# A change to a kernel

A Trainium2 kernel in raw Bass. Each change is traced through the code before it is run; then its result is given, and at the end why.

## The inputs

From the reference program:

~~~python
D_MODEL = 1024
BATCH = 1
SEQ = 256
DEPTH = 1
NORM_EPS = 1e-6
GDN_HEADS = 4
GDN_HEAD_DIM = 128
GDN_WIDTH = GDN_HEADS * GDN_HEAD_DIM
GDN_CONV = 4
GDN_CHUNK = 64
NSA_HEADS = 8
NSA_KV_GROUPS = 2
NSA_GROUP_HEADS = NSA_HEADS // NSA_KV_GROUPS
NSA_HEAD_DIM = 64
NSA_WIDTH = NSA_HEADS * NSA_HEAD_DIM
NSA_KV_WIDTH = NSA_KV_GROUPS * NSA_HEAD_DIM
CMP_BLOCK = 32
CMP_STRIDE = 16
CMP_HIDDEN = 128
SEL_BLOCK = 64
SEL_COUNT = 16
WINDOW = 512
Q_BLOCK = 128
ROPE_THETA = 500000.0
ROPE_DIM = NSA_HEAD_DIM // 4
FORCED_SCORE = 1000.0
NEG_INF = -1e30
FFN_HIDDEN = -(-8 * D_MODEL // (3 * 256)) * 256
IN_SIZES = (3 * GDN_WIDTH, GDN_WIDTH, GDN_HEADS, GDN_HEADS,
            NSA_WIDTH, NSA_KV_WIDTH, NSA_KV_WIDTH, NSA_KV_WIDTH, NSA_KV_WIDTH, NSA_KV_WIDTH, NSA_KV_WIDTH,
            3 * NSA_HEADS, D_MODEL, D_MODEL)
IN_WIDTH = 4 * GDN_WIDTH + 2 * GDN_HEADS + NSA_WIDTH + 6 * NSA_KV_WIDTH + 3 * NSA_HEADS + 2 * D_MODEL
D_MIX = D_MODEL
HEAD_DIM = 64
TOP_K = 2
def setup_inputs(seed=0):
    out = dict(first_inputs(seed))
    for name, value in second_inputs(seed + 1).items():
        if name != "x":
            out[name + "_2"] = value
    return out
def setup_inputs(seed=0):
    import zlib
    import numpy as np
    out = dict(_drawn_inputs(seed))
    spreads = {}
    factors = {'cmp_pos_k': 8.0,
     'cmp_pos_v': 5.399,
     'f_b_in_2': 2.828,
     'f_freq_2': 3.152,
     'norm2_g_2': 3.166,
     'b_group_2': 5.32,
     'b_router_2': 6.145,
     'final_g_2': 2.954}
    for name, (base, spread) in spreads.items():
        noise = np.random.default_rng([zlib.crc32(name.encode()), seed]).standard_normal(out[name].shape)
        drawn = base * np.exp(spread * noise) if base else spread * noise
        out[name] = jnp.asarray(drawn.astype(out[name].dtype))
    for name, factor in factors.items():
        out[name] = (out[name] * factor).astype(out[name].dtype)
    return out
~~~

## The kernel

This version passes the check below. Parts that the changes do not touch are left out, as marked.

~~~python
from contextlib import ExitStack
import concourse.bass as bass
from concourse import mybir
F32 = mybir.dt.float32
I32 = mybir.dt.int32
ALU = mybir.AluOpType
ACT = mybir.ActivationFunctionType
AX_X = mybir.AxisListType.X
P = 128
T = 256
NB = T // P
D = 1024
KT = D // P
H_GDN, DH_GDN = 4, 128
CHUNK = 64
# ... lines 16 to 19 left out
NSA_H, NSA_G, NSA_D = 8, 2, 64
NSA_R = NSA_H // NSA_G
ROPE_HALF = NSA_D // 8
N_HEADS64 = NSA_H + 6 * NSA_G
CMP_BLOCK, CMP_STRIDE = 32, 16
N_CMP = (T - CMP_BLOCK) // CMP_STRIDE + 1
# ... lines 26 to 40 left out
BANK = 512
# ... lines 42 to 46 left out
IDENT, ONES, RANK, CUM, STRICT, LEVEL0 = range(6)
N_LEVEL = 6
DFT_C, DFT_S, CAUSAL, SAME = range(LEVEL0 + N_LEVEL, LEVEL0 + N_LEVEL + 4)
N_SQ = SAME + 1
# ... lines 51 to 61 left out
C_SUM = C_BLK + NSA_H
C_EPS = C_SUM + 2 * NSA_G * N_CMP
C_FIN = C_EPS + 1
C_PICK = C_FIN + KT
N_COLS = C_PICK + N_GRP + N_EXP
R_ALOG, R_DT, R_ONORM = 0, 4, 8
R_FIN1 = R_ONORM + DH_GDN
R_FIN2 = R_FIN1 + D
R_BIAS = R_FIN2 + D
R_IOTA = R_BIAS + N_GRP + N_EXP
# ... lines 72 to 81 stand in the diff
    "ffn_tensor": [("qkv_projected", 2), ("block_made", 35), ("projected", 10), ("plain_made", 2), ("product_made", 7 * (N_FC - 1)), ("down_made", N_FC - 1), ("last_product", 7)],
    "ffn_vector": [("h_sums_ready", 1), ("gated_ready", N_FC), ("low_banks_read", 1)],
    "sums_vector": [("in_sums_ready", 15), ("gu_sums_ready", 3 * (N_FC - 1)), ("dn_sums_ready", N_FC)],
    "copies_scalar": [("main_copied", 15), ("main_out", 3 * (N_FC - 1))],
    "adds_vector": [("blocks_summed", 20), ("gate_summed", 2 * (N_FC - 1))],
    "gate_scalar": [("plain_gate_ready", 1), ("gate_ready", 2 * (N_FC - 1))],
# ... lines 88 to 104 left out
def since(stage, n):
    return PLACE.get(stage, (stage, 0))[1] + n
# ... lines 107 to 114 left out
def spread(ap, axis, n):
    ap = ap.unsqueeze(axis)
    shape = list(ap.shape)
    shape[axis] = n
    return ap.broadcast_to(shape)
def two_layer_program(nc, dram, dump=None):
    with ExitStack() as ctx:
        sig = Signals(nc, ctx)
        def sb(name, *shape, dt=F32):
            return ctx.enter_context(nc.sbuf_tensor("sb_" + name, [P, *shape], dt))[:]
        ps = ctx.enter_context(nc.psum_tensor("ps", [P, 8, BANK], F32))[:]
        ring = sb("ring", SLOTS, 4096)
        squares = sb("squares", N_SQ, P)
        cols = sb("cols", N_COLS)
# ... lines 129 to 132 left out
        own = sb("own", 6, 1024)
        raw = sb("raw", CT, T + TAPS - 1)
        silu_z = sb("silu_z", NB, 512)
        nsa = sb("nsa", NB, N_HEADS64, NSA_D)
# ... lines 137 to 139 left out
        small = sb("small", 512)
        ring_units = ring[:, 4:6, :].rearrange("p s (u n) -> p (s u) n", n=1024)
        unit = [ring_units[:, u, :] for u in range(8)] + [own[:, u, :] for u in range(6)]
        raw_flat = raw.rearrange("p c t -> p (c t)")
        per_head = lambda u: u.rearrange("p (b h n) -> p b h n", b=NB, h=H_GDN)
        convT = ring_units[:, 0:3, :].rearrange("p u (c t) -> p (u c) t", t=T)
        qkT_sq = raw.rearrange("p c t -> p (c t)")[:, 0:2048].rearrange("p (c t) -> p c t", t=T)
        qT = ring_units[:, 0, :].rearrange("p (h b t) -> p b h t", h=H_GDN, b=NB)
# ... lines 148 to 154 stand in the diff
        aT, inv, invT, mid = (per_block(unit[u][:, 0:512]) for u in (9, 10, 11, 13))
        off_of = lambda n: per_block(unit[12][:, 512 * (n % 2):512 * (n % 2) + 512])
        DIAGONAL = (slice(0, CHUNK), slice(CHUNK, P))
        by_half = lambda n: ps[:, 2 + n, :].rearrange("p (b h t) -> p b h t", b=NB, h=H_GDN)
        diag = lambda bank, b: ps[:, bank + b, 0:H_GDN * CHUNK].rearrange("p (h n) -> p h n", h=H_GDN)
        kbg, kd, vb = (per_head(raw_flat[:, u * 1024:(u + 1) * 1024]) for u in range(3))
        uu, wT, vnew = per_head(unit[12]), per_head(unit[13]), per_head(unit[9])
        state = unit[2].rearrange("p (s h n) -> p s h n", s=2, h=H_GDN)
        o_gdn, o_sq = per_head(unit[10]), per_head(unit[11])
        oaT = own[:, 2, :].rearrange("p (h t) -> p h t", t=T)
        piece = lambda n, w: small[:, n:n + w].rearrange("p (b h) -> p b h", b=NB)
        sp_y, sp_m, g_tok, gc, gl = (piece(8 * n, 8) for n in range(5))
        e_last, beta_g, o_ss = (piece(8 * n, 8) for n in range(5, 8))
        pair = lambda bank: ps[:, bank:bank + 2, :].rearrange("p b (h n) -> p b h n", h=H_GDN)
        sq = lambda n: squares[:, n, :]
        ident = sq(IDENT)
        rope = misc[:, 64:704].rearrange("p (i b h d) -> p i b h d", i=2, b=NB, h=N_HEADS64)
# ... lines 172 to 217 left out
        flat_of = lambda t: t.rearrange("p a n -> p (a n)")
# ... lines 219 to 223 left out
        x_spread, x_wide = merge[:, 1, 0, 0:T].rearrange("p (b n) -> p b n", b=NB), merge[:, 0, 0, 0:T]
# ... lines 225 to 261 left out
        filt_norm = small[:, 72:76]
# ... lines 263 to 271 left out
        z_odd = nsa_flat[:, 0:2 * DH2].rearrange("p (c n) -> p c n", n=DH2)
        zF = merge_flat[:, 2048:4096].rearrange("p (s c n) -> p s c n", s=2, c=2)
        prodF = nsa_flat[:, 1024:2048].rearrange("p (s c n) -> p s c n", s=2, c=2)
        cross = gatedT_flat.rearrange("p (s c n) -> p s c n", s=2, c=2)
        specF = hT.rearrange("p k t -> p (k t)").rearrange("p (s c n) -> p s c n", s=2, c=2)
# ... lines 277 to 283 stand in the diff
        wide_scale = small[:, 128:128 + T]
        hyena_bank = lambda n: 4 + (n + 2) % 4
        y_hy = own[:, 1, :].rearrange("p (c t) -> p c t", t=T)
        y_fo = silu_z.rearrange("p b n -> p (b n)").rearrange("p (c t) -> p c t", t=T)
        y_sq_hy, y_sq_fo = m_unit[2], nsa_flat[:, 1024:2048]
# ... lines 289 to 294 left out
        eq_both = small[:, 320:448].rearrange("p (k b e) -> p k b e", k=2, b=NB)
# ... lines 296 to 300 left out
        more, counts, base = vec(564, N_EXP), vec(596, N_EXP), vec(628, N_EXP)
# ... lines 302 to 304 left out
        first, second = vec(1440, NB).rearrange("p (b e) -> p b e", e=1), vec(1442, NB).rearrange("p (b e) -> p b e", e=1)
# ... lines 306 to 342 left out
        def item_steps(pe):
# ... lines 344 to 351 left out
            def turn(bank, part):
# ... lines 353 to 389 left out
        def item_picks(dve, link, par, between=None):
# ... lines 391 to 417 left out
            def link(ins):
                count[0] += 1
                ins.then_inc(sig(name), 1)
                eng.wait_ge(sig(name), count[0])
# ... lines 422 to 434 left out
        def _(sp):
            sp.dma_start(x[:, 0, :], dram["x"][:, 0, :]).then_inc(sig("x0_loaded"), 16)
            sp.dma_start(squares[:, IDENT, :], dram["squares"][:, IDENT, :]).then_inc(sig("ident_loaded"), 16)
            sp.dma_start(cols, dram["cols"]).then_inc(sig("cols_loaded"), 16)
# ... lines 439 to 557 left out
            def load_spare_down(n):
                sp.dma_start(SPARE_DOWN[n], down[:, n * BANK:(n + 1) * BANK]).then_inc(sig("spare_down_loaded"), 16)
# ... lines 560 to 573 left out
            sp.dma_start(hT_flat, down[:, 0:4 * BANK]).then_inc(sig("spare_down_loaded"), 16)
# ... lines 575 to 627 left out
        def _(pool):
# ... lines 629 to 631 left out
            for t in (inv, invT):
                for r in DIAGONAL:
                    pool.tensor_copy(t[r].rearrange("p b h n -> p (b h) n"), spread(ident[r, r], 1, NB * H_GDN)).then_inc(sig("inverse_started"), 1)
# ... lines 635 to 638 left out
        def _(pe):
# ... lines 640 to 648 left out
            def project_block(c, b):
                w = arrived(pe, ("w_in", c)).rearrange("p (k n) -> p k n", n=BANK)
                width = 288 if c == 6 else BANK
                n = 2 * (c - 6) + b
                if n >= 4:
                    pe.wait_ge(sig("projected_out"), n - 3)
                for k in range(KT):
                    m = pe.matmul(ps[:, (n + 2) % 4, 0:width], hT[:, k, b * P:(b + 1) * P], w[:, k, 0:width],
                                  start=(k == 0), stop=(k == KT - 1))
                m.then_inc(sig("projected"), 1)
            def project(c):
                for b in range(NB):
                    project_block(c, b)
# ... lines 662 to 670 left out
            pe.wait_ge(sig("warm_ready"), since("warm_ready", 1))
# ... lines 672 to 682 left out
            for part, tiles in enumerate((range(0, 2), range(2, 4), range(4, KT))):
                if part < 2:
                    pe.wait_ge(sig(f"w_in0_{part}_loaded"), 16)
                else:
                    pe.wait_ge(sig("x_spread"), since("x_spread", 1))
                    for b in range(NB):
                        m = pe.matmul(ps[:, 6, b * P:(b + 1) * P], x_spread[:, b, :], ident, start=True, stop=True)
                    m.then_inc(sig("x_widened"), 1)
# ... lines 691 to 705 left out
            def project_blocks(c):
                summed, copied = 4 * (c - 1), 3 * (c - 1)
                arrived(pe, ("w_in", c))
                if c < 3:
                    a, b = (lambda row, k: in_block(c, k, row)), h_block
                    left, right = in_sums[c], h_right
                else:
                    a, b = (lambda row, k: h_block(k, row)), (lambda k, col: in_block(c, k, col))
                    left, right = h_left, in_sums[c]
                if c == 1:
                    pe.wait_ge(sig("h_scaled"), since("h_scaled", 1))
# ... lines 717 to 724 left out
                block_product(c, 0, left[:, 1], right[:, 1], False)
                block_product(c, 2, left[:, 0], right[:, 0], True)
                pe.wait_ge(sig("in_sums_ready"), since("in_sums_ready", copied + 2))
                pe.wait_ge(sig("main_copied"), since("main_copied", copied + 2))
                block_product(c, 0, left[:, 2], right[:, 2], False)
                pe.wait_ge(sig("in_sums_ready"), since("in_sums_ready", copied + 3))
                pe.wait_ge(sig("blocks_summed"), since("blocks_summed", summed + 1))
                block_product(c, 1, a(1, 1), right[:, 3], True)
                block_product(c, 3, left[:, 3], b(1, 1), True)
            for c in IN_BLOCKS:
                project_blocks(c)
            pe.wait_ge(sig("main_copied"), since("main_copied", 3 * len(IN_BLOCKS)))
            project_block(6, 0)
            pe.wait_ge(sig("blocks_summed"), since("blocks_summed", 4 * len(IN_BLOCKS)))
            project_block(6, 1)
# ... lines 740 to 768 stand in the diff
                pe.wait_ge(sig(done), since(done, 1))
                for b in range(NB):
                    for h in range(H_GDN):
                        m = pe.transpose(pair(4 + 2 * n)[:, b, h, :], src[:, b, h, :], ident)
                m.then_inc(sig("kv_turned"), 1)
            project_block(9, 1)
            pe.wait_ge(sig("kd_ready"), since("kd_ready", 1))
            def attention_step(t):
                if t == 0:
                    pe.wait_ge(sig("roped"), since("roped", 1))
                    for s in range(2):
                        for g in range(NSA_G):
                            for b in range(NB):
                                for l2 in range(2):
                                    at = (2 * s + g) * P + b * CHUNK
                                    m = pe.matmul(ps[l2 * NSA_D:(l2 + 1) * NSA_D, 7, at:at + CHUNK], nsa[:, b, 8 + 2 * s + g, :],
# ... lines 785 to 803 left out
                elif t == 3:
                    pe.wait_ge(sig("nsa_const_loaded"), 48)
# ... lines 806 to 850 left out
            def job_turn(q):
# ... lines 852 to 855 left out
                else:
                    pe.wait_ge(sig("projected_out"), 9)
# ... lines 858 to 870 left out
            pe.wait_ge(sig("projected_out"), 8)
# ... lines 872 to 933 left out
            pe.wait_ge(sig("o_copied"), since("o_copied", 1))
# ... lines 935 to 1010 left out
            def gate_up_plain():
# ... lines 1012 to 1014 left out
                for c in range(4):
# ... lines 1016 to 1018 left out
                    if c == 0:
                        pe.wait_ge(sig("x2_spread"), since("x2_spread", 1))
                        for b in range(NB):
                            wide = pe.matmul(ps[:, 2, b * P:(b + 1) * P], spread_scale[:, b, :], ident, start=True, stop=True)
# ... lines 1023 to 1233 left out
            pe.matmul(ps[:, 3, 32:64], sq(ONES), chosen[:, 0, :], start=False, stop=True).then_inc(sig("ranks_made"), 1)
# ... lines 1235 to 1276 left out
            def last_item(par, n):
# ... lines 1278 to 1291 left out
                for i in range(2):
                    pe.wait_ge(sig(f"last_down{i}_loaded"), 16)
                    item_down(ITEM_SLOTS[par][2], 1 - i, slice(i, i + 1)).then_inc(sig("last_down_made"), 1)
# ... lines 1295 to 1334 left out
        def _(act):
            link = chain(act, "act_chain")
            def root(values, ready, n, done):
                act.wait_ge(sig(ready), since(ready, n))
                act.activation(values, values, ACT.Sqrt).then_inc(sig(done), 1)
            for b in range(NB):
                act.wait_ge(sig(f"x{b}_loaded"), 16)
                act.activation(merge[:, b, 1, :], x[:, b, :], ACT.Square, accum_out=stat[:, b:b + 1]).then_inc(sig("x_squared"), 1)
            act.wait_ge(sig("x_squared"), since("x_squared", NB))
            act.wait_ge(sig("cols_loaded"), 16)
            act.activation(stat[:, 0:NB], stat[:, 0:NB], ACT.Sqrt, bias=cols[:, C_EPS:C_EPS + 1], scale=1.0 / D).then_inc(sig("x_root"), 1)
            act.wait_ge(sig("x_widened"), since("x_widened", 1))
            act.activation(x_wide, ps[:, 6, 0:T], ACT.Copy).then_inc(sig("x_wide_ready"), 1)
            for c in IN_BLOCKS:
                for j, after in enumerate((1, 3, 5)):
# ... lines 1350 to 1352 left out
                    act.activation(in_part[j], in_bank(c, 0), ACT.Copy).then_inc(sig("main_copied"), 1)
                if c == 3:
                    act.wait_ge(sig("blocks_summed"), since("blocks_summed", 12))
                    act.activation(flat_of(silu_z), flat_of(silu_z), ACT.Silu)
# ... lines 1357 to 1359 left out
            act.wait_ge(sig("conv_ready"), since("conv_ready", 1))
            link(act.activation(convT.rearrange("p c t -> p (c t)"), convT.rearrange("p c t -> p (c t)"), ACT.Silu))
            act.activation(qkT_sq.rearrange("p c t -> p (c t)"), convT[:, 0:8, :].rearrange("p c t -> p (c t)"),
                           ACT.Square).then_inc(sig("qk_squared"), 1)
            flat = nsa.rearrange("p b h d -> p b (h d)")
            for b in range(NB):
                act.wait_ge(sig("projected"), since("projected", 1 + b))
# ... lines 1367 to 1385 stand in the diff
            act.activation(e_last, e_last, ACT.Exp)
            act.activation(beta_g, gc, ACT.Exp).then_inc(sig("decays_ready"), 1)
            merge_gates(8, 14)
            def attention_step(t):
                if t == 0:
                    for b in range(NB):
                        act.wait_ge(sig("nq_turned"), since("nq_turned", b + 1))
                        act.activation(nqT[:, :, b * P:(b + 1) * P], ps[:, 4 + b, :].rearrange("p (r t) -> p r t", t=P), ACT.Copy)\
                           .then_inc(sig("nq_ready"), 1)
                    act.wait_ge(sig("nk_turned"), since("nk_turned", 1))
                    act.activation(nkT.rearrange("p s t -> p (s t)"), ps[:, 6, :], ACT.Copy).then_inc(sig("nk_ready"), 1)
                elif t == 1:
                    act.wait_ge(sig("hid_made"), since("hid_made", 1))
                    act.activation(hid_part, ps[:, 4, 0:P], ACT.Copy).then_inc(sig("hid_ready"), 1)
# ... lines 1400 to 1404 left out
                elif t == 5:
                    act.wait_ge(sig("s_cmp_ready"), 1)
                    act.activation(p_cmp, p_cmp, ACT.Exp, scale=float(NSA_D) ** -0.5).then_inc(sig("exp_cmp_ready"), 1)
                elif t == 6:
                    act.wait_ge(sig("p_cmp_turned"), 1)
                    act.activation(p_cmpT.rearrange("p b t -> p (b t)"), ps[:, 7, 0:256], ACT.Copy).then_inc(sig("p_cmpT_ready"), 1)
# ... lines 1411 to 1428 left out
            for n in range(N_LEVEL):
                for b in range(NB if n else 0):
                    act.wait_ge(sig("mid_made"), NB * (n - 1) + b + 1)
                    act.activation(mid[:, b], diag(0, b), ACT.Copy).then_inc(sig("mid_ready"), 1)
                if n == 4:
                    act.wait_ge(sig("projected"), since("projected", 9))
                    act.activation(merge[:, 0, 1, BANK:], ps[:, 6, :], ACT.Copy).then_inc(sig("projected_out"), 1)
                attention_step(2 * n)
                attention_step(2 * n + 1)
            for b in range(NB):
                act.wait_ge(sig("uw_made"), b + 1)
                act.wait_ge(sig("inverse_ready"), NB * (N_LEVEL - 1) + b + 1)
                act.activation(uu[:, b], pair(0)[:, b], ACT.Copy).then_inc(sig("uw_ready"), 1)
            act.wait_ge(sig("uw_made"), NB + 1)
            for n, r in enumerate(DIAGONAL):
                act.activation(wT[:, :, :, r], by_half(n), ACT.Copy).then_inc(sig("uw_ready"), 1)
# ... lines 1445 to 1447 left out
            act.activation(o_gdn, pair(2), ACT.Copy).then_inc(sig("o_copied"), 1)
            act.wait_ge(sig("o_copied"), since("o_copied", 1))
            act.activation(o_sq, o_gdn, ACT.Square).then_inc(sig("o_squared"), 1)
# ... lines 1451 to 1455 left out
            act.activation(oaT.rearrange("p h (b t) -> p b h t", b=NB), pair(0), ACT.Copy).then_inc(sig("oa_ready"), 1)
            for t in range(OUTPUTS_TURNED, FILL_STEPS):
                attention_step(t)
            act.wait_ge(sig("projected_out"), 9)
            act.activation(merge[:, 0, 1, BANK:], merge[:, 0, 1, BANK:], ACT.Sigmoid).then_inc(sig("projected_out"), 1)
            act.wait_ge(sig("projected"), since("projected", 10))
            act.activation(merge[:, 1, 1, BANK:], ps[:, 3, :], ACT.Sigmoid).then_inc(sig("projected_out"), 1)
# ... lines 1463 to 1466 left out
            def merged_out(b):
                for half in range(2):
                    n = 2 * b + half
                    act.wait_ge(sig("merge_turned"), since("merge_turned", n + 1))
                    act.activation(hT[:, 4 * half:4 * half + 4, b * P:(b + 1) * P],
                                   ps[:, n, :].rearrange("p (k t) -> p k t", t=P), ACT.Copy).then_inc(sig("mergedT_ready"), 1)
# ... lines 1473 to 1475 left out
            def x2_square(b):
                act.wait_ge(sig("x2_summed"), since("x2_summed", 2 * b + 2))
                act.activation(merge[:, 1, 1, :], x[:, b, :], ACT.Square, accum_out=stat[:, b:b + 1]).then_inc(sig("x2_squared"), 1)
                act.wait_ge(sig("x2_squared"), since("x2_squared", b + 1))
# ... lines 1480 to 1488 left out
            act.activation(stat[:, 0:NB], stat[:, 0:NB], ACT.Sqrt, bias=cols[:, C_EPS:C_EPS + 1], scale=1.0 / D).then_inc(sig("row_root"), 1)
            act.wait_ge(sig("x2_widened"), since("x2_widened", 1))
            act.activation(wide_scale, ps[:, 2, 0:T], ACT.Copy).then_inc(sig("x2_wide_ready"), 1)
            act.wait_ge(sig("plain_scaled"), 1)
            act.activation(gated[0].rearrange("p i t -> p (i t)"), gated[0].rearrange("p i t -> p (i t)"), ACT.Silu).then_inc(sig("plain_gate_ready"), 1)
            for n in range(1, N_FC):
                made, summed = 7 * (n - 1), 2 * (n - 1)
                for j, after in enumerate((1, 3, 5)):
                    act.wait_ge(sig("product_made"), since("product_made", made + after))
                    act.activation(gu_part_of(n, j), made_half(n, 0), ACT.Copy).then_inc(sig("main_out"), 1)
# ... lines 1499 to 1503 left out
            for src, ready, total in ((x[:, 0, :], 1, 0), (x[:, 1, :], 2, 1), (merge[:, 0, 0, :], 3, 4), (merge[:, 1, 0, :], 4, 5)):
# ... lines 1505 to 1508 left out
                if ready == 2:
                    act.wait_ge(sig("kernF_made"), since("kernF_made", 1))
                    act.activation(kern_odd, ps[:, 2:4, :], ACT.Copy).then_inc(sig("kern_odd_ready"), 1)
# ... lines 1512 to 1514 left out
            for b in range(NB):
                act.activation(x[:, b, :], merge[:, b, 0, :], ACT.Copy, scale=stat[:, b:b + 1]).then_inc(sig("x3_ready"), 1)
            act.wait_ge(sig("scale_spread"), since("scale_spread", 1))
            for b in range(NB):
                act.wait_ge(sig("four_projected"), since("four_projected", b + 1))
                act.activation(u_four[:, b, :], ps[:, 4 + b, :], ACT.Copy, scale=stat[:, 8 + b:9 + b]).then_inc(sig("four_ready"), 1)
            act.wait_ge(sig("scale_wide"), since("scale_wide", 1))
            act.activation(wide_scale, ps[:, 3, 0:T], ACT.Copy).then_inc(sig("scale_ready"), 1)
            for ct in range(NHT):
                act.wait_ge(sig("four1_made"), since("four1_made", ct + 1))
                act.activation(four1[:, ct, :], ps[:, ct, 0:T], ACT.Copy).then_inc(sig("four1_ready"), 1)
            act.wait_ge(sig("four2_made"), since("four2_made", 1))
            cosines = ps[:, 0:2, :].rearrange("p b (c t) -> p (b c) t", t=T)[:, :, 0:N_COS]
            act.activation(four_even, cosines, ACT.Copy).then_inc(sig("four_even_ready"), 1)
            act.activation(y_fo[:, :, 0:N_COS:T // 2], cosines[:, :, 0:N_COS:T // 2], ACT.Copy).then_inc(sig("four_even_ready"), 1)
# ... lines 1530 to 1533 left out
            act.activation(root_fo, root_fo, ACT.Sqrt).then_inc(sig("fo_root"), 1)
            for b in range(NB):
                act.wait_ge(sig("z_turned"), since("z_turned", b + 1))
                act.activation(z_tok[:, b, :], ps[:, 4 + b, :], ACT.Copy).then_inc(sig("z_tok_ready"), 1)
# ... lines 1538 to 1540 left out
            for f in range(2):
                act.wait_ge(sig("zF_made"), since("zF_made", f + 1))
                act.activation(z_odd[:, f, :], ps[:, 4 + f, :], ACT.Copy).then_inc(sig("z_odd_ready"), 1)
# ... lines 1544 to 1548 left out
            act.activation(root_hy, root_hy, ACT.Sqrt).then_inc(sig("hy_root"), 1)
# ... lines 1550 to 1562 left out
            act.activation(stat[:, 0:NB], stat[:, 0:NB], ACT.Sqrt, bias=cols[:, C_EPS:C_EPS + 1], scale=1.0 / D).then_inc(sig("row_root"), 1)
            for b in range(NB):
                act.wait_ge(sig("logitsT_made"), since("logitsT_made", b + 1))
                act.activation(logitsT[:, b, :], ps[:, 5 - b, 0:P], ACT.Copy).then_inc(sig("logitsT_ready"), 1)
            act.wait_ge(sig("ex_ready"), since("ex_ready", 1))
            act.activation(ex, ex, ACT.Exp).then_inc(sig("ex_out"), 1)
            for b in range(NB):
                act.activation(xn[:, b, :], x[:, b, :], ACT.Copy, scale=stat[:, b:b + 1]).then_inc(sig("xn_ready"), 1)
            def silu_gate():
                return act.activation(silu_g.rearrange("p (c h s) -> p c h s", c=2, h=2), by_tile(ps[:, 3, 0:256])[:, :, 0:2, :], ACT.Silu)
            def rows_part_out(n):
                act.wait_ge(sig("gathered"), n + 1)
                act.activation(rows_part, ps[:, 0, 0:256], ACT.Copy).then_inc(sig("rows_part_ready"), 1)
            def silu_table():
                act.activation(stat[:, 15:16], cols[:, C_EPS:C_EPS + 1], ACT.Silu)
            def item_out(n, last=False):
                act.wait_ge(sig("item_gu_made"), n + 1)
                act.activation(gu_part, ps[:, 2, 0:256], ACT.Copy).then_inc(sig("gu_part_ready"), 1)
# ... lines 1581 to 1584 left out
                if not last:
                    act.wait_ge(sig("item_down_made"), n + 1)
                    act.activation(down_part, ps[:, 1, Q_COLS:2 * Q_COLS], ACT.Copy).then_inc(sig("down_out"), 1)
# ... lines 1588 to 1610 left out
            act.activation(stat[:, 0:NB], stat[:, 0:NB], ACT.Sqrt, bias=cols[:, C_EPS:C_EPS + 1], scale=1.0 / D).then_inc(sig("row_root"), 1)
            act.wait_ge(sig("last_scale_ready"), 1)
            act.wait_ge(sig("last_gained"), 2)
            for half in range(2):
                part = x[:, 0, half * BANK:(half + 1) * BANK]
                act.activation(part, part, ACT.Copy, scale=stat[:, 0:1]).then_inc(sig("out_scalar"), 1)
        @block.vector
        def _(dve):
# ... lines 1619 to 1628 left out
            def h_out(n):
                b, half = n // 2, n % 2
                dve.wait_ge(sig("x_turned"), since("x_turned", n + 1))
                dve.tensor_tensor(h_raw[:, 4 * half:4 * half + 4, b * P:(b + 1) * P], ps[:, n, :].rearrange("p (k t) -> p k t", t=P),
                                  spread(cols[:, C_MIX + 4 * half:C_MIX + 4 * half + 4], 2, P), ALU.mult).then_inc(sig("h_ready"), 1)
            dve.memset(zeros, 0.0).then_inc(sig("warm_ready"), 1)
# ... lines 1635 to 1637 left out
            dve.wait_ge(sig("x_root"), since("x_root", 1))
            link(dve.reciprocal(stat[:, 0:NB], stat[:, 0:NB]))
            dve.tensor_copy(x_spread, spread(stat[:, 0:NB], 2, P)).then_inc(sig("x_spread"), 1)
# ... lines 1641 to 1679 left out
            dve.wait_ge(sig("x_wide_ready"), since("x_wide_ready", 1))
# ... lines 1681 to 1684 left out
            ins.then_inc(sig("h_scaled"), 1)
            dve.wait_ge(sig("h_scaled"), since("h_scaled", 1))
# ... lines 1687 to 1695 left out
            def conv_step(group, k):
                for ct in range(4 * group, 4 * group + 4):
                    tap = cols[:, C_CONV + k * CT + ct:C_CONV + k * CT + ct + 1]
                    src = raw[:, ct, k:k + T]
                    if k == 0:
                        ins = dve.tensor_scalar(convT[:, ct, :], src, tap, None, ALU.mult)
                    else:
                        ins = dve.scalar_tensor_tensor(convT[:, ct, :], src, tap, convT[:, ct, :], ALU.mult, ALU.add)
                if (group, k) == (2, TAPS - 1):
# ... lines 1705 to 1710 stand in the diff
                    for j in (0, 2):
                        ins = left_sums(h_left, lambda row, k: h_block(k, row), j)
                    link(ins)
                    link(left_sums(h_left, lambda row, k: h_block(k, row), 1))
                    link(left_sums(h_left, lambda row, k: h_block(k, row), 3))
                made, copied = 7 * (c - 1), 3 * (c - 1)
                one, two, three = (as_home(c, part) for part in in_part)
                bank = lambda j: as_home(c, in_bank(c, j))
# ... lines 1719 to 1732 left out
                dve.tensor_tensor(in_home(c, 0, 0), one, bank(1), ALU.add).then_inc(sig("blocks_summed"), 1)
# ... lines 1734 to 1737 left out
                link(dve.tensor_tensor(two, two, bank(2), ALU.add))
# ... lines 1739 to 1741 left out
                dve.tensor_tensor(in_home(c, 1, 1), three, bank(2), ALU.add).then_inc(sig("blocks_summed"), 1)
                dve.wait_ge(sig("block_made"), since("block_made", made + 6))
                dve.tensor_tensor(in_home(c, 1, 0), three, bank(1), ALU.add).then_inc(sig("blocks_summed"), 1)
                dve.wait_ge(sig("block_made"), since("block_made", made + 7))
                dve.tensor_tensor(in_home(c, 0, 1), two, bank(3), ALU.add).then_inc(sig("blocks_summed"), 1)
                conv_meanwhile(3)
            dve.wait_ge(sig("blocks_summed"), since("blocks_summed", 4 * len(IN_BLOCKS)))
            dve.wait_ge(sig("projected_out"), 2)
            dve.wait_ge(sig("rows_loaded"), 16)
# ... lines 1751 to 1770 stand in the diff
                for h in range(H_GDN):
# ... lines 1772 to 1790 stand in the diff
            link(dve.tensor_tensor(flat(decayT), flat(decayT), spread(sq(CUM), 1, NB * H_GDN), ALU.mult))
            link(dve.tensor_tensor(flat(decay_strict), flat(decayT), spread(sq(STRICT), 1, NB * H_GDN), ALU.mult))
            dve.wait_ge(sig("kk_ready"), since("kk_ready", 1))
            for r in DIAGONAL:
                ins = dve.tensor_tensor(aT[r], pair(4)[r, :, :, r], decay_strict[r, :, :, r], ALU.mult)
            ins.then_inc(sig("a_ready"), 1)
# ... lines 1797 to 1803 stand in the diff
                dve.tensor_tensor(kbg[:, b], pair(4)[:, b], spread(beta_g[:, b], 2, P), ALU.mult)
                dve.tensor_tensor(kd[:, b], pair(4)[:, b], spread(e_last[:, b], 2, P), ALU.mult)
            dve.wait_ge(sig("kv_turned"), since("kv_turned", 2))
            for b in range(NB):
                ins = dve.tensor_tensor(vb[:, b], pair(6)[:, b], spread(beta[:, b], 2, P), ALU.mult)
            ins.then_inc(sig("kd_ready"), 1)
            dve.wait_ge(sig("inverse_started"), 4)
            z_gained = silu_z.rearrange("p b (h n) -> p (b h) n", h=H_GDN)
            dve.tensor_tensor(z_gained, z_gained, spread(rows[:, R_ONORM:R_ONORM + P], 1, NB * H_GDN), ALU.mult)
            gates = lambda b, kind: ctl[:, b, 0:24].rearrange("p (h k) -> p h k", k=3)[:, :, kind]
            mx, total = (soft[:, n:n + 16].rearrange("p (b h) -> p b h", b=NB) for n in (64, 80))
            def attention_step(t):
                if t == 0:
# ... lines 1817 to 1826 left out
                    dve.memset(unit[7][:, 0:64], 0.0).then_inc(sig("hid_zeroed"), 1)
# ... lines 1828 to 1837 left out
                elif t == 4:
# ... lines 1839 to 1845 left out
                    dve.tensor_tensor(p_cmp, p_cmp, spread(mx, 3, CMP_STRIDE), ALU.subtract).then_inc(sig("s_cmp_ready"), 1)
# ... lines 1847 to 1866 left out
            def job_maxima(q):
# ... lines 1868 to 1879 left out
                dve.tensor_scalar(mine, mine, -float(NSA_D) ** -0.5, None, ALU.mult).then_inc(sig("maxima_ready"), 1)
# ... lines 1881 to 1898 left out
            def level_off(n, b):
                dve.tensor_tensor(off_of(n)[:, b], aT[:, b], spread(sq(LEVEL0 + n)[:, 0:CHUNK], 1, H_GDN), ALU.mult).then_inc(sig("off_ready"), 1)
            for n in range(N_LEVEL):
# ... lines 1902 to 1905 left out
                for b in range(NB):
# ... lines 1907 to 1913 left out
                    dve.tensor_tensor(invT[:, b], invT[:, b], diag(0, b) if n else off_of(0)[:, b], ALU.subtract).then_inc(sig("inverse_ready"), 1)
# ... lines 1915 to 1918 left out
            for c in range(N_CHUNK):
# ... lines 1920 to 1922 left out
                if c < N_CHUNK - 1:
# ... lines 1924 to 1938 left out
                    dve.tensor_tensor(vnew[rows_to, to], uu[rows_to, to], ps[rows_to, 0, :].rearrange("p (h n) -> p h n", h=H_GDN),
                                      ALU.subtract).then_inc(sig("vnew_ready"), 1)
                attention_step(2 * N_LEVEL + 2 * c + 1)
            attention_step(2 * (N_LEVEL + N_CHUNK))
            dve.wait_ge(sig("o_copied"), since("o_copied", 1))
            z_heads = silu_z.rearrange("p b (h n) -> p b h n", h=H_GDN)
            dve.tensor_tensor(z_heads, o_gdn, z_heads, ALU.mult)
            dve.wait_ge(sig("o_squared"), since("o_squared", 1))
            link(dve.tensor_reduce(o_ss, o_sq, AX_X, ALU.add))
            dve.tensor_scalar(o_ss, o_ss, 1.0 / DH_GDN, EPS, ALU.mult, ALU.add).then_inc(sig("o_mean"), 1)
# ... lines 1949 to 1966 left out
            def h2_out(b, half):
                dve.wait_ge(sig("x2_turned"), since("x2_turned", 2 * b + half + 1))
                dve.tensor_tensor(h2_raw[:, 4 * half:4 * half + 4, b * P:(b + 1) * P], ps[:, 4 + 2 * b + half, :].rearrange("p (k t) -> p k t", t=P),
                                  spread(cols[:, C_FFN + 4 * half:C_FFN + 4 * half + 4], 2, P), ALU.mult).then_inc(sig("h2_ready"), 1)
# ... lines 1971 to 2130 left out
            root1, root2, scale = stat[:, 0:NB], stat[:, 4:4 + NB], stat[:, 8:8 + NB]
# ... lines 2132 to 2401 left out
def _constants(np):
    i = np.arange(P)
    sq = np.zeros((N_SQ, P, P), np.float32)
    same = i[:, None] // CHUNK == i[None, :] // CHUNK
    sq[IDENT] = np.eye(P)
    sq[CUM] = same & (i[:, None] <= i[None, :])
    sq[SAME] = same
    sq[STRICT] = same & (i[:, None] < i[None, :])
# ... lines 2410 to 2415 left out
    sq[ONES] = 1
# ... lines 2417 to 2420 left out
        sq[DFT_C, s, s] = np.cos(ang)
        sq[DFT_S, s, s] = -np.sin(ang)
    sq[CAUSAL] = np.where(i[None, :] <= i[:, None], 0, NEG)
    sq[RANK] = i[:, None] < i[None, :]
# ... lines 2425 to 2433 left out
    both = np.concatenate([np.cos(wt)[:, 0:N_COS], np.sin(wt)[:, 1:N_SIN + 1]], 1) / np.sqrt(T * NSA_D)
# ... lines 2435 to 2445 left out
    rope = np.zeros((2, T, N_HEADS64, ROPE_HALF), f32)
    rope[0] = 1
# ... lines 2448 to 2452 left out
    add = np.where(vis > 0, 0, NEG)
# ... lines 2454 to 2456 left out
def _layout(np, x):
    f = lambda n: np.asarray(x[n], np.float32)
    feat = lambda v: v.reshape(-1, P).T
    tiles = lambda w: w.reshape(w.shape[0] // P, P, w.shape[1]).transpose(1, 0, 2)
# ... lines 2461 to 2464 left out
    cols = np.concatenate([w[:, :a], w[:, a + ctl:kv], w[:, kv:kv + 3 * NSA_H], w[:, a:a + ctl],
# ... lines 2466 to 2482 left out
    add = ((i[:, None] // 64 == to // n_blocks) & (i[:, None] % 32 == to % n_blocks)).astype(np.float32)
    pos = [f(n)[0].reshape(CMP_A, P).T for n in ("cmp_pos_k", "cmp_pos_v")]
    one = np.ones((P, 2), np.float32)
    one[0, 1] = 0
# ... lines 2487 to 2491 left out
    row = np.concatenate([f("gdn_a_log")[0], f("gdn_dt_bias")[0], f("gdn_out_norm_gain")[0], f("final_norm_gain"),
                          f("final_g_2"), f("b_group_2")[0], f("b_router_2")[0].reshape(-1),
                          np.arange(64, dtype=np.float32), np.arange(N_EXP, dtype=np.float32) - 1000])
# ... lines 2495 to 2516 left out
~~~

## The check

Each version is built for the chip and then run in the instruction-level simulator with its race detector on. The run must end, and the outputs must be finite and agree with the reference within bounds. A version can fail by a data race, a semaphore race, a deadlock, NaN or inf, wrong values, a read of memory that it has not written, or a refusal by the build. The simulator fills memory that was never written with NaN and refuses most reads of bytes that still belong to an earlier tile.

## Change 1, to the kernel above

~~~diff
--- before.py
+++ after.py
@@ -72,10 +72,10 @@
 R_BIG = R_IOTA + 64
 N_ROWS = R_BIG + N_EXP
 SHARED = {
-    "delta_vector": [("warm_ready", 1), ("x_spread", 1), ("h_scaled", 1), ("conv_ready", 1), ("y_ready", 1), ("g_spread", 2), ("gc_read", 1), ("kb_ready", 1), ("gc_out", 1), ("roped", 1),
+    "delta_vector": [("warm_ready", 1), ("x_spread", 1), ("h_scaled", 1), ("conv_ready", 1), ("y_ready", 1), ("norms_inverse", 1), ("norms_read", 1), ("g_spread", 2), ("gc_read", 1), ("roped", 1), ("kb_ready", 1), ("gc_out", 1),
         ("a_ready", 1), ("qk_ready", 1), ("kd_ready", 1), ("o_mean", 1), ("o_normed", 1), ("x2_spread", 1), ("h2_scaled", 1)],
-    "delta_scalar": [("x_squared", 2), ("x_root", 1), ("x_wide_ready", 1), ("qk_squared", 1), ("softplus_ready", 1), ("norms_ready", 1), ("exp_gc_ready", 1), ("decays_ready", 1), ("o_copied", 1), ("o_squared", 1), ("x2_squared", 2), ("x2_wide_ready", 1)],
-    "delta_tensor": [("x_widened", 1), ("qk_summed", 1), ("gc_ready", 1), ("kk_ready", 1), ("kv_turned", 2), ("x2_widened", 1)],
+    "delta_scalar": [("x_squared", 2), ("x_root", 1), ("x_wide_ready", 1), ("qk_squared", 1), ("norms_ready", 1), ("softplus_ready", 1), ("g_ready", 1), ("exp_gc_ready", 1), ("decays_ready", 1), ("o_copied", 1), ("o_squared", 1), ("x2_squared", 2), ("x2_wide_ready", 1)],
+    "delta_tensor": [("x_widened", 1), ("qk_summed", 1), ("norms_spread", 1), ("gc_ready", 1), ("g_widened", 1), ("kk_ready", 1), ("kv_turned", 2), ("x2_widened", 1)],
     "rows_normed": [("x2_summed", 4)],
     "rows_turned": [("x_turned", 4), ("merge_turned", 4), ("x2_turned", 4), ("x3_turned", 4), ("x4_turned", 4)],
     "rows_ready": [("h_ready", 4), ("h2_ready", 4), ("h3_ready", 4), ("h4_ready", 2)],
@@ -148,7 +148,10 @@
         kT = ring_units[:, 1, :].rearrange("p (h b t) -> p b h t", h=H_GDN, b=NB)
         vT = ring_units[:, 2, :].rearrange("p (h b t) -> p b h t", h=H_GDN, b=NB)
         kbT, qgT = per_head(unit[3]), per_head(unit[4])
-        g_lhs, beta_lhs = per_head(unit[5]), per_head(unit[6])
+        quarter = lambda n: slice(32 * n, 32 * n + 32)
+        norms = own[:, 4, 0:BANK]
+        g_tall, beta_tall = (unit[5][:, n * T:(n + 1) * T].rearrange("p (b h n) -> p b h n", b=NB, h=H_GDN) for n in range(2))
+        g_rows = unit[6][:, 0:BANK]
         decay_strict, qk_decay = per_head(unit[5]), per_head(unit[6])
         decayT, exp_gc = per_head(unit[7]), per_head(unit[8])
         per_block = lambda u: u.rearrange("p (b h n) -> p b h n", b=NB, h=H_GDN)
@@ -277,7 +280,6 @@
         kern_odd = gatedT_flat.rearrange("p (f n) -> p f n", n=DH2)
         by_sign = lambda part: kernF[:, 2 * part:2 * part + 2]
         paired = lambda v: v.rearrange("p (t b) -> p b t", b=NB)
-        quarter = lambda ct: slice(32 * ct, 32 * ct + 32)
         def four2_of(part, ct, n):
             return ps[:, 2 * part + ct // 2, (ct % 2) * T:(ct % 2) * T + n]
         spread_scale = merge[:, :, 1, 0:P]
@@ -740,29 +742,38 @@
             pe.wait_ge(sig("squares_loaded"), 16)
             pe.wait_ge(sig("qk_squared"), since("qk_squared", 1))
             for n in range(4):
-                m = pe.matmul(ps[:, 4 + n, :], sq(ONES), qkT_sq[:, 2 * n:2 * n + 2, :].rearrange("p c t -> p (c t)"),
+                m = pe.matmul(ps[quarter(n), 4, :], sq(ONES)[:, 0:32], qkT_sq[:, 2 * n:2 * n + 2, :].rearrange("p c t -> p (c t)"),
                               start=True, stop=True)
             m.then_inc(sig("qk_summed"), 1)
             project_block(7, 0)
+            pe.wait_ge(sig("norms_inverse"), since("norms_inverse", 1))
+            for n in range(4):
+                m = pe.matmul(ps[:, 4 + n, :], sq(ONES)[quarter(n), :], norms[quarter(n), :], start=True, stop=True)
+            m.then_inc(sig("norms_spread"), 1)
+            project_block(7, 1)
+            pe.wait_ge(sig("norms_read"), since("norms_read", 1))
             pe.wait_ge(sig("g_spread"), since("g_spread", 2))
-            pe.wait_ge(sig("norms_ready"), since("norms_ready", 1))
-            for b in range(NB):
-                for h in range(H_GDN):
-                    pe.matmul(pair(4)[:, b, h, :], g_lhs[:, b, h, :], sq(CUM), start=True, stop=True)
-                    pe.matmul(pair(6)[:, b, h, :], beta_lhs[:, b, h, :], ident, start=True, stop=True)
-            pe.wait_ge(sig("projected_out"), 2)
+            for h in range(H_GDN):
+                for n in range(4):
+                    tall, right = ((g_tall, sq(CUM)), (beta_tall, ident))[n // 2]
+                    pe.matmul(ps[quarter(n), 4, h * P:(h + 1) * P], tall[:, n % 2, h, :], right, start=True, stop=True)
             gt = g_tok.rearrange("p b h -> p (b h)")
-            pe.matmul(ps[:, 2, 0:8], sq(CUM), gt, start=True, stop=True)
-            pe.matmul(ps[:, 2, 8:16], sq(SAME), gt, start=True, stop=True).then_inc(sig("gc_ready"), 1)
-            project_block(7, 1)
+            pe.matmul(ps[:, 5, 0:8], sq(CUM), gt, start=True, stop=True)
+            pe.matmul(ps[:, 5, 8:16], sq(SAME), gt, start=True, stop=True).then_inc(sig("gc_ready"), 1)
+            project_block(8, 0)
+            pe.wait_ge(sig("g_ready"), since("g_ready", 1))
             pe.wait_ge(sig("gc_read"), since("gc_read", 1))
-            project(8)
+            for n in range(4):
+                m = pe.matmul(ps[:, 4 + n, :], sq(ONES)[quarter(n), :], g_rows[quarter(n), :], start=True, stop=True)
+            m.then_inc(sig("g_widened"), 1)
+            project_block(8, 1)
             pe.wait_ge(sig("kb_ready"), since("kb_ready", 1))
             pe.wait_ge(sig("gc_out"), since("gc_out", 1))
             for b in range(NB):
                 for h in range(H_GDN):
-                    pe.matmul(pair(4)[:, b, h, :], kT[:, b, h, :], kbT[:, b, h, :], start=True, stop=True)
-                    m = pe.matmul(pair(6)[:, b, h, :], kT[:, b, h, :], qT[:, b, h, :], start=True, stop=True)
+                    for first, right in ((4, kbT), (6, qT)):
+                        for r in DIAGONAL:
+                            m = pe.matmul(pair(first)[r, b, h, r], kT[:, b, h, r], right[:, b, h, r], start=True, stop=True)
             m.then_inc(sig("kk_ready"), 1)
             project_block(9, 0)
             for n, (src, done) in enumerate(((kT, "a_ready"), (vT, "qk_ready"))):
@@ -1367,19 +1378,20 @@
                 act.activation(flat[:, b, 1024:1280], ps[:, 2 + b, 0:256], ACT.Copy)
                 act.activation(ctl[:, b, 0:28], ps[:, 2 + b, 256:284], ACT.Sigmoid)
                 act.activation(ctl[:, b, 28:32], ps[:, 2 + b, 284:288], ACT.Copy).then_inc(sig("projected_out"), 1)
+            act.wait_ge(sig("qk_summed"), since("qk_summed", 1))
+            act.activation(norms, ps[:, 4, :], ACT.Sqrt, bias=cols[:, C_EPS:C_EPS + 1]).then_inc(sig("norms_ready"), 1)
             act.wait_ge(sig("y_ready"), since("y_ready", 1))
             link(act.activation(sp_m, sp_y, ACT.Abs))
             link(act.activation(sp_m, sp_m, ACT.Exp, scale=-1.0))
             link(act.activation(sp_m, sp_m, ACT.Ln, bias=1.0))
             act.activation(small[:, 64:68], rows[:, R_ALOG:R_ALOG + 4], ACT.Exp).then_inc(sig("softplus_ready"), 1)
-            act.wait_ge(sig("qk_summed"), since("qk_summed", 1))
-            act.activation(flat_of(own[:, 4:6, :]), ps[:, 4:8, :].rearrange("p u n -> p (u n)"), ACT.Sqrt, bias=cols[:, C_EPS:C_EPS + 1])\
-               .then_inc(sig("norms_ready"), 1)
             def merge_gates(first, end):
                 for n in range(first, end):
                     branch, half, b = (n - 8) // 4, (n - 8) // 2 % 2, n % 2
                     columns_out(n, merge[:, b, branch, half * BANK:(half + 1) * BANK], ACT.Sigmoid).then_inc(sig("projected_out"), 1)
             act.wait_ge(sig("gc_ready"), since("gc_ready", 1))
+            act.activation(g_rows, ps[:, 4, :], ACT.Copy, scale=1.0 / 32).then_inc(sig("g_ready"), 1)
+            act.wait_ge(sig("g_widened"), since("g_widened", 1))
             act.activation(exp_gc.rearrange("p b h n -> p b (h n)"), ps[:, 4:6, :], ACT.Exp).then_inc(sig("exp_gc_ready"), 1)
             act.wait_ge(sig("gc_out"), since("gc_out", 1))
             link(act.activation(decayT.rearrange("p b h n -> p (b h n)"), decayT.rearrange("p b h n -> p (b h n)"), ACT.Exp))
@@ -1705,6 +1717,20 @@
                     ins.then_inc(sig("conv_ready"), 1)
                 else:
                     link(ins)
+            def rope_rows():
+                dve.wait_ge(sig("nsa_const_loaded"), 48)
+                dve.wait_ge(sig("projected_out"), 2)
+                tmp = [own[:, 4:6, :].rearrange("p u n -> p (u n)")[:, 320 * n:320 * n + 320]
+                       .rearrange("p (b h d) -> p b h d", b=NB, h=N_HEADS64) for n in range(4)]
+                for b in range(NB):
+                    x1, x2 = nsa[:, b, :, 0:ROPE_HALF], nsa[:, b, :, ROPE_HALF:2 * ROPE_HALF]
+                    dve.tensor_tensor(tmp[0][:, b], x1, rope[:, 0, b], ALU.mult)
+                    dve.tensor_tensor(tmp[1][:, b], x2, rope[:, 1, b], ALU.mult)
+                    dve.tensor_tensor(tmp[2][:, b], x2, rope[:, 0, b], ALU.mult)
+                    link(dve.tensor_tensor(tmp[3][:, b], x1, rope[:, 1, b], ALU.mult))
+                    dve.tensor_tensor(x1, tmp[0][:, b], tmp[1][:, b], ALU.subtract)
+                    ins = dve.tensor_tensor(x2, tmp[2][:, b], tmp[3][:, b], ALU.add)
+                ins.then_inc(sig("roped"), 1)
             dve.wait_ge(sig("raw_padded"), 1)
             for c in IN_BLOCKS:
                 if c == 2:
@@ -1751,20 +1777,24 @@
             dve.wait_ge(sig("squares_loaded"), 16)
             dve.tensor_tensor(sp_y, ctl[:, :, 28:32], spread(rows[:, R_DT:R_DT + 4], 1, NB), ALU.add).then_inc(sig("y_ready"), 1)
             dve.wait_ge(sig("y_ready"), since("y_ready", 1))
+            dve.wait_ge(sig("norms_ready"), since("norms_ready", 1))
+            dve.reciprocal(norms, norms).then_inc(sig("norms_inverse"), 1)
+            dve.wait_ge(sig("norms_spread"), since("norms_spread", 1))
+            wide = lambda bank: ps[:, bank:bank + 2, :].rearrange("p u (c t) -> p (u c) t", t=T)
+            dve.scalar_tensor_tensor(convT[:, 0:4, :], convT[:, 0:4, :], float(DH_GDN) ** -0.5 / 32, wide(4), ALU.mult, ALU.mult)
+            dve.scalar_tensor_tensor(convT[:, 4:8, :], convT[:, 4:8, :], 1.0 / 32, wide(6), ALU.mult, ALU.mult).then_inc(sig("norms_read"), 1)
+            dve.wait_ge(sig("norms_read"), since("norms_read", 1))
             dve.wait_ge(sig("softplus_ready"), since("softplus_ready", 1))
             link(dve.scalar_tensor_tensor(sp_y, sp_y, 0.0, sp_m, ALU.max, ALU.add))
             link(dve.scalar_tensor_tensor(g_tok, sp_y, -1.0, spread(small[:, 64:68], 1, NB), ALU.mult, ALU.mult))
-            dve.tensor_copy(g_lhs, spread(g_tok, 3, P)).then_inc(sig("g_spread"), 1)
+            dve.tensor_copy(g_tall, spread(g_tok, 3, 32)).then_inc(sig("g_spread"), 1)
             beta = ctl[:, :, 24:28]
-            dve.tensor_copy(beta_lhs, spread(beta, 3, P)).then_inc(sig("g_spread"), 1)
+            dve.tensor_copy(beta_tall, spread(beta, 3, 32)).then_inc(sig("g_spread"), 1)
             dve.wait_ge(sig("gc_ready"), since("gc_ready", 1))
-            link(dve.tensor_copy(small[:, 24:40], ps[:, 2, 0:16]))
+            link(dve.tensor_copy(small[:, 24:40], ps[:, 5, 0:16]))
             dve.tensor_tensor(e_last, gl, gc, ALU.subtract).then_inc(sig("gc_read"), 1)
-            rs = own[:, 4:6, :].rearrange("p u (c t) -> p (u c) t", t=T)
-            dve.wait_ge(sig("norms_ready"), since("norms_ready", 1))
-            link(dve.reciprocal(rs, rs))
-            dve.scalar_tensor_tensor(convT[:, 0:4, :], convT[:, 0:4, :], float(DH_GDN) ** -0.5, rs[:, 0:4, :], ALU.mult, ALU.mult)
-            link(dve.tensor_tensor(convT[:, 4:8, :], convT[:, 4:8, :], rs[:, 4:8, :], ALU.mult))
+            rope_rows()
+            dve.wait_ge(sig("g_widened"), since("g_widened", 1))
             dve.tensor_tensor(kbT, kT, pair(6), ALU.mult).then_inc(sig("kb_ready"), 1)
             dve.wait_ge(sig("exp_gc_ready"), since("exp_gc_ready", 1))
             for b in range(NB):
@@ -1772,19 +1802,6 @@
                     ins = dve.tensor_scalar(decayT[:, b, h, :], pair(4)[:, b, h, :], gc[:, b, h:h + 1], 0.0,
                                             ALU.subtract, ALU.min)
             ins.then_inc(sig("gc_out"), 1)
-            dve.wait_ge(sig("nsa_const_loaded"), 48)
-            dve.wait_ge(sig("projected_out"), 2)
-            tmp = [own[:, 4:6, :].rearrange("p u n -> p (u n)")[:, 320 * n:320 * n + 320]
-                   .rearrange("p (b h d) -> p b h d", b=NB, h=N_HEADS64) for n in range(4)]
-            for b in range(NB):
-                x1, x2 = nsa[:, b, :, 0:ROPE_HALF], nsa[:, b, :, ROPE_HALF:2 * ROPE_HALF]
-                dve.tensor_tensor(tmp[0][:, b], x1, rope[:, 0, b], ALU.mult)
-                dve.tensor_tensor(tmp[1][:, b], x2, rope[:, 1, b], ALU.mult)
-                dve.tensor_tensor(tmp[2][:, b], x2, rope[:, 0, b], ALU.mult)
-                link(dve.tensor_tensor(tmp[3][:, b], x1, rope[:, 1, b], ALU.mult))
-                dve.tensor_tensor(x1, tmp[0][:, b], tmp[1][:, b], ALU.subtract)
-                ins = dve.tensor_tensor(x2, tmp[2][:, b], tmp[3][:, b], ALU.add)
-            ins.then_inc(sig("roped"), 1)
             dve.wait_ge(sig("decays_ready"), since("decays_ready", 1))
             dve.tensor_tensor(qgT, qT, exp_gc, ALU.mult)
             flat = lambda u: u.rearrange("p b h n -> p (b h) n")
@@ -1797,7 +1814,9 @@
             dve.wait_ge(sig("a_ready"), since("a_ready", 1))
             for b in range(NB):
                 dve.tensor_tensor(off_of(0)[:, b], aT[:, b], spread(sq(LEVEL0)[:, 0:CHUNK], 1, H_GDN), ALU.mult).then_inc(sig("off_ready"), 1)
-            dve.tensor_tensor(qk_decay, pair(6), decayT, ALU.mult).then_inc(sig("qk_ready"), 1)
+            for r in DIAGONAL:
+                ins = dve.tensor_tensor(qk_decay[r, :, :, r], pair(6)[r, :, :, r], decayT[r, :, :, r], ALU.mult)
+            ins.then_inc(sig("qk_ready"), 1)
             link(dve.tensor_tensor(beta_g, beta_g, beta, ALU.mult))
             dve.wait_ge(sig("kv_turned"), since("kv_turned", 1))
             for b in range(NB):
~~~

### Trace

1. The hunks, in order.
 - `SHARED`: delta_vector gains norms_inverse and norms_read, and roped moves ahead of kb_ready. delta_scalar puts norms_ready before softplus_ready and adds g_ready. delta_tensor adds norms_spread and g_widened.
 - Views: `norms` = own[4], columns 0:512; `g_tall`/`beta_tall` = unit 5, columns 0:256 and 256:512; `g_rows` = unit 6, columns 0:512. `quarter` moves up.
 - PE: 32-row sums in bank 4, widening into banks 4 to 7, `gc` in bank 5 instead of 2, kk only on diagonal blocks.
 - ACT: one-bank Sqrt before the softplus; `g_rows` copy before `exp_gc`.
 - DVE: `rope_rows` as a function, moved earlier; norm scaling reads PSUM; `qk_decay` written only on diagonal blocks.

2. Shared counts. DVE now issues y_ready, norms_inverse, norms_read, g_spread twice, gc_read, roped (inside `rope_rows()`), kb_ready, gc_out, a_ready. The list has that order. ACT issues qk_squared, norms_ready, softplus_ready, g_ready, exp_gc_ready, decays_ready, as listed. PE issues qk_summed, norms_spread, gc_ready, g_widened, kk_ready, kv_turned. Each list belongs to one engine, so `since` gives the right thresholds.

3. Can the waits form a cycle? PE posts qk_summed after qk_squared. ACT needs only that for norms_ready. DVE posts y_ready first, then waits norms_ready and posts norms_inverse. PE runs block (7,0), n=2, bank 0, which has no `projected_out` wait, then meets norms_inverse and posts norms_spread. DVE posts norms_read, waits softplus_ready (ACT needs only y_ready and rows), and posts g_spread. PE runs block (7,1), n=3, bank 1, then posts gc_ready. ACT posts g_ready and DVE gc_read. PE runs block (8,0), n=4, needing projected_out ≥ 1, already given by the two ACT copies of block 6. Then g_widened releases ACT and DVE; exp_gc_ready and gc_out follow; block (8,1), n=5, needs only 2. Block (9,0), n=6, needs 3, which by the printed order is `merge_gates(8, 14)` after decays_ready; that needs gc_out and nothing later from PE. No cycle in printed lines.

4. Does moving rope earlier add one? It waits `nsa_const_loaded` 48 and `projected_out` 2. The latter is available. The loader of the constants is in left-out SP lines; whether it waits on kb_ready or gc_out is not shown, and nothing printed says it does.

5. Norm sums. For n=0, `ps[quarter(0), 4, :]` takes ONES[:,0:32] (K=128, M=32) with channels 0 and 1, 512 columns, one bank. n=3 writes partitions 96:128 with channels 6 and 7. The Trainium skill's PSUM page says a zero region is the bank times the quadrants written, so the four starts do not disturb one another; different column tiles may share a bank. All 128 partitions are written before ACT reads bank 4.

6. Widening. K=32, ONES[quarter(n), :] against norms[quarter(n), :], giving 32/norm in bank 4+n on all partitions. The four row tiles go to four different banks, so the row-tile collision does not arise. Operand partitions start at 0, 32, 64 and 96, matching on both sides. DVE uses `wide(4)` for convT 0:4: bank 4 halves are channels 0 and 1, bank 5 halves 2 and 3; `wide(6)` gives 4 to 7. The factor 1/32 cancels the sum, and q retains 128^-0.5. Each DVE instruction has one PSUM tensor input, which is legal.

7. Is `norms` free when ACT writes it, now ahead of its y_ready wait? ACT has passed `projected` for block (6,1), which PE issues only after `blocks_summed` reached 4*len(IN_BLOCKS). So the projection sums on DVE are complete. DVE inverts only after norms_ready, PE reads after norms_inverse, and rope overwrites own[4] only after DVE has seen norms_spread and then gc_ready.

8. Log-decay rows. For h=0, n=0..3 give g block 0, g block 1, beta block 0, beta block 1 in the four quadrants, columns 0:128; h=3 ends at 384:512. Each matmul is a whole group, so a repeated start clears bits and leaves the finished columns' data. norms_read protects the bank-4 and bank-5 readers. `gc` in bank 5 is read by DVE while ACT reads bank 4: different banks. PE overwrites banks 4 to 7 only after both g_ready and gc_read.

9. Widening g_rows multiplies by 32 values already scaled by 1/32, exactly. Banks 4 and 5 become gc for b=0,1, and 6 and 7 beta, as `pair(4)` and `pair(6)` expect. ACT takes exp of banks 4:6 while DVE multiplies kT by banks 6:8; DVE turns to pair(4) only after exp_gc_ready.

10. Removed waits. PE's `projected_out` 2 guarded bank 2 for gc; bank 2 is now touched only by block (8,0), whose own wait covers block 6. The old norms_ready wait of PE is carried by norms_inverse. The old DVE links after scaling are replaced by a wait on norms_read before kT is read.

11. Reuse of units 5 and 6. decay_strict overwrites unit 5 after decays_ready, hence after PE's gc_ready reads. qk_decay overwrites unit 6 after kk_ready, hence after g_widened.

12. Rope body: tmp 0 to 3 take columns 0:1280 of own[4:6]; the link on the fourth product precedes the writes of x1 and x2. The b slices are disjoint. Later users of units 12 and 13 come after PE waits or later DVE steps.

13. kk: output `pair(first)[r, b, h, r]` with M=64, N=64 at partitions 0 and 64. `aT` already reads only `pair(4)[r, :, :, r]`, and qk now reads only the written blocks. kv transposes still wait a_ready and qk_ready, the latter on the last qk multiply.

14. What of qk_decay's off-diagonal blocks? Formerly decayT, masked by CUM, made them zero. Now b=0 retains g_rows values there and b=1 retains old ring contents. A reader taking all 128 rows with all 128 columns would add garbage. That reader is in left-out PE lines. The scan's printed DVE line works on `vnew[rows_to, to]`, half a block at a time, which fits a reader by half but does not prove it.

15. New local names: `first` and `right` become PE locals, `wide` a DVE local. `first` is also an outer view used in the routing; no printed PE line uses it after the loop.

16. Weighing: orders, banks, factors and operand starts all close on printed lines. The riskiest new access among them is PE overwriting banks 4 to 7 with widened g, closed by `pe.wait_ge(sig("g_ready"), ...)` and the gc_read wait. The remaining doubt is qk_decay's unwritten blocks, which would show as wrong values if a whole block were read; then the constant load for rope. A pass is the forecast.

Verdict before the run: it passes the check (chance of passing: 73 in 100).

### Result

The version passed the check.

## Why change 1 passed

A near version failed with a data race:

~~~text
PsumBankConflict: PSUM bank conflict (core 0): PE WRITE(ps) and the earlier PE WRITE(ps) both use PSUM bank 4, partitions 0-31, and nothing orders them: the earlier instruction is PE instruction #306 and engine PE is only synchronized with PE instructions through #297. PSUM collision: two Tensor Engine matmuls from different row tiles (stationary operands at SBUF partitions 0 and 32, tiling mode 32x128) write the same PSUM bank quadrant (partitions 0-127 and 0-127) without ordering. The PE array runs different row tiles of one tiling mode concurrently; on trn2 this is NRT error 1004 (PSUM_COLLISION) at 4 or more fp32 columns per matmul and silently wrong sums at 1-2 columns.
[cut]
~~~

From that version to this one (the hunks that bear on the fault; one other is left out):

~~~diff
--- before.py
+++ after.py
@@ -152,5 +152,5 @@
         norms = own[:, 4, 0:BANK]
         g_tall, beta_tall = (unit[5][:, n * T:(n + 1) * T].rearrange("p (b h n) -> p b h n", b=NB, h=H_GDN) for n in range(2))
-        g_rows = unit[6][:, 0:2 * T].rearrange("p (i b t) -> p i b t", i=2, b=NB)
+        g_rows = unit[6][:, 0:BANK]
         decay_strict, qk_decay = per_head(unit[5]), per_head(unit[6])
         decayT, exp_gc = per_head(unit[7]), per_head(unit[8])
@@ -754,7 +754,8 @@
             pe.wait_ge(sig("norms_read"), since("norms_read", 1))
             pe.wait_ge(sig("g_spread"), since("g_spread", 2))
-            for b in range(NB):
-                for i, (tall, right) in enumerate(((g_tall, sq(CUM)), (beta_tall, ident))):
-                    pe.matmul(ps[:, 4, i * T + b * P:i * T + (b + 1) * P], tall[:, b].rearrange("p h n -> p (h n)"), right, start=True, stop=True)
+            for h in range(H_GDN):
+                for n in range(4):
+                    tall, right = ((g_tall, sq(CUM)), (beta_tall, ident))[n // 2]
+                    pe.matmul(ps[quarter(n), 4, h * P:(h + 1) * P], tall[:, n % 2, h, :], right, start=True, stop=True)
             gt = g_tok.rearrange("p b h -> p (b h)")
             pe.matmul(ps[:, 5, 0:8], sq(CUM), gt, start=True, stop=True)
@@ -763,8 +764,6 @@
             pe.wait_ge(sig("g_ready"), since("g_ready", 1))
             pe.wait_ge(sig("gc_read"), since("gc_read", 1))
-            for turn in range(H_GDN):
-                for n in range(4):
-                    i, b, h = n // 2, n % 2, (n + turn) % H_GDN
-                    m = pe.matmul(ps[:, 4 + n, h * P:(h + 1) * P], sq(ONES)[quarter(h), :], g_rows[quarter(h), i, b, :], start=True, stop=True)
+            for n in range(4):
+                m = pe.matmul(ps[:, 4 + n, :], sq(ONES)[quarter(n), :], g_rows[quarter(n), :], start=True, stop=True)
             m.then_inc(sig("g_widened"), 1)
             project_block(8, 1)
~~~

The easiest place to break is the widening of the log-decay rows, four K=32 matmuls whose stationary operands start at partitions 0, 32, 64 and 96. These are different row tiles. The PSUM page says different row tiles may not write one bank at the same time, that software must order them, and that a collision raises an error or gives wrong sums. The message states the same rule.

The passing line is `pe.matmul(ps[:, 4 + n, :], sq(ONES)[quarter(n), :], g_rows[quarter(n), :], ...)`: row tile n writes only bank 4+n. That works because the preceding sums write `ps[quarter(n), 4, h * P:(h + 1) * P]`. Each quadrant holds one (g or beta, block) pair and the four heads lie along the columns, so one 512-column matmul fills a bank. Those sums are column tiles sharing bank 4, which the page allows. The norms widening has the same form.

The near version put heads on the quadrants, so bank 4+n received `quarter(h)` with `h = (n + turn) % H_GDN`. Bank 4 took row tile 0 in turn 0 and row tile 1 in turn 1 with no wait between. The message's bank 4, partitions 0 and 32 and mode 32x128 fit that pair; it is likely the one, as the instructions are given by number only.

On a chip. No chip run of this version is shown, and a pass in the simulator leaves that open.

The trace in hindsight. Step 6 comes nearest: "The four row tiles go to four different banks, so the row-tile collision does not arise". It says so only for the norms. Step 9 checks the scale and bank contents of the second widening without repeating the row-tile test, and step 16 names the waits on `g_ready` and `gc_read` as the closing lines, not the one-tile-per-bank layout that the near version lacked.



Steps 4 and 14 rested on left-out lines. The pass settles both in the simulator: the rope constants arrive without deadlock, and the unwritten off-diagonal blocks of `qk_decay` spoil no checked value.

To carry over. When full-height matmuls are split into 32-row pieces, list for every PSUM bank which stationary start partitions write it. Two different ones of one tiling mode that write the same quadrant of a bank need an ordering wait or an explicit drain, or separate banks or quadrants, while column tiles may share a bank.
